# A change to a kernel

A Trainium2 kernel in Tile. Each change is traced through the code before it is run; then its result is given, and at the end why.

## The inputs

From the reference program:

~~~python
D_MODEL = 1024
BATCH = 1
SEQ = 2048
DEPTH = 1
HEAD_DIM = 64
SB_HEADS = 8
SB_WIDTH = SB_HEADS * HEAD_DIM
DIFF_HEADS = 4
DIFF_QK_WIDTH = DIFF_HEADS * 2 * HEAD_DIM
DIFF_V_DIM = 2 * HEAD_DIM
DIFF_WIDTH = DIFF_HEADS * DIFF_V_DIM
BLOCK_Q = 128
NORM_EPS = 1e-6
SPLIT_SIZES = (SB_WIDTH, SB_WIDTH, SB_WIDTH, SB_WIDTH,
               DIFF_QK_WIDTH, DIFF_QK_WIDTH, DIFF_WIDTH, DIFF_WIDTH,
               D_MODEL, D_MODEL)
IN_COLS = sum(SPLIT_SIZES)
kernel_name = "stickbreak_diffattn_gated_hybrid"
_drawn_inputs = setup_inputs
def setup_inputs(seed: int = 0) -> dict:
    key = jax.random.key(seed)
    ks = jax.random.split(key, 14)
    f32 = jnp.float32
    nrm = lambda k, shape, s: jax.random.normal(k, shape, f32) * s
    return {
        "x": nrm(ks[0], (BATCH, SEQ, D_MODEL), 1.0),
        "pre_norm_g": 1.0 + nrm(ks[1], (DEPTH, D_MODEL), 0.02),
        "w_in": nrm(ks[2], (DEPTH, D_MODEL, IN_COLS), D_MODEL ** -0.5),
        "b_gate": nrm(ks[3], (DEPTH, 2 * D_MODEL), 0.02),
        "lambda_q1": nrm(ks[4], (DEPTH, HEAD_DIM), 0.1),
        "lambda_k1": nrm(ks[5], (DEPTH, HEAD_DIM), 0.1),
        "lambda_q2": nrm(ks[6], (DEPTH, HEAD_DIM), 0.1),
        "lambda_k2": nrm(ks[7], (DEPTH, HEAD_DIM), 0.1),
        "subln_g": 1.0 + nrm(ks[8], (DEPTH, DIFF_V_DIM), 0.02),
        "w_o_sb": nrm(ks[9], (DEPTH, SB_WIDTH, D_MODEL), SB_WIDTH ** -0.5),
        "w_o_diff": nrm(ks[10], (DEPTH, DIFF_WIDTH, D_MODEL), DIFF_WIDTH ** -0.5),
        "w_out": nrm(ks[11], (DEPTH, D_MODEL, D_MODEL), D_MODEL ** -0.5),
        "post_norm_g": 1.0 + nrm(ks[12], (DEPTH, D_MODEL), 0.02),
    }
def setup_inputs(seed=0):
    import zlib
    import numpy as np
    out = dict(_drawn_inputs(seed))
    spreads = {}
    factors = {'b_gate': 8.0,
     'lambda_k1': 3.14,
     'lambda_q2': 3.304,
     'subln_g': 4.951,
     'post_norm_g': 4.086}
    for name, (base, spread) in spreads.items():
        noise = np.random.default_rng([zlib.crc32(name.encode()), seed]).standard_normal(out[name].shape)
        drawn = base * np.exp(spread * noise) if base else spread * noise
        out[name] = __import__('jax').numpy.asarray(drawn.astype(out[name].dtype))
    for name, factor in factors.items():
        out[name] = (out[name] * factor).astype(out[name].dtype)
    return out
~~~

## The kernel

This version passes the check below.

~~~python
from contextlib import ExitStack
import concourse.bass as bass
import concourse.tile as tile
from concourse import mybir
from concourse.masks import make_identity
from concourse._compat import with_exitstack
F32 = mybir.dt.float32
F32R = mybir.dt.float32r
BF16 = mybir.dt.bfloat16
I32 = mybir.dt.int32
AF = mybir.ActivationFunctionType
ALU = mybir.AluOpType
AX = mybir.AxisListType
PSUM = bass.MemoryType.PSUM
DRAM = bass.MemoryType.DRAM
P = 128
S = 2048
DM = 1024
NC = DM // P
HALF = 1024
CH = 512
CQ = 256
NPAIR = 4
NDIFF = 4
EPS = 1e-6
LATER = 50
LATER_AV = 200
LEAD = 1
SIDES = ((2, 2, 2, 2, 2, 2, 2, 6), (2, 2, 2, 2, 2, 2, 2, 6))
SCALE = 0.125
LAMBDA_INIT = 0.2
SLOPES = [2.0 ** (-8.0 * (h + 1) / NDIFF) for h in range(NDIFF)]
BIG = 1e30
OFF = dict(sb_q=0, sb_k=512, sb_v=1024, sb_z=1536, df_q=2048, df_k=2560, df_v=3072, df_z=3584, g=4096)
def key_chunks(L):
    out, c = [], 0
    while L - c > 0:
        rest = L - c
        w = min(CH, rest)
        if CH < rest < CH + 256:
            w = rest - 256
        out.append((c, w))
        c += w
    return out
@with_exitstack
def hybrid_layer(ctx: ExitStack, tc: tile.TileContext, x, pre_g, w_in, b_gate, lq1, lk1, lq2, lk2, subln_g, w_o_sb, w_o_df, w_out, post_g, out):
    nc = tc.nc
    x2, out2, w2 = x[0], out[0], w_in[0]
    const = ctx.enter_context(tc.tile_pool(name="const", bufs=1))
    dram = ctx.enter_context(tc.tile_pool(name="dram", bufs=1, space=DRAM))
    hpool = ctx.enter_context(tc.tile_pool(name="hpool", bufs=2))
    small = ctx.enter_context(tc.tile_pool(name="small", bufs=4))
    psS = ctx.enter_context(tc.tile_pool(name="psS", bufs=3, space=PSUM))
    psT = ctx.enter_context(tc.tile_pool(name="psT", bufs=2, space=PSUM))
    psO = ctx.enter_context(tc.tile_pool(name="psO", bufs=1, space=PSUM))
    psP = ctx.enter_context(tc.tile_pool(name="psP", bufs=2, space=PSUM))
    ident = const.tile([P, P], F32, name="ident")
    make_identity(nc, ident)
    identb = const.tile([P, P], BF16, name="identb")
    nc.vector.tensor_copy(identb, ident)
    maskb = const.tile([P, P], BF16, name="maskb")
    nc.gpsimd.memset(maskb, 0.0)
    nc.gpsimd.affine_select(maskb, maskb, pattern=[[-1, P]], compare_op=ALU.is_gt, fill=-BIG, base=0, channel_multiplier=1)
    tc.cur_priority += 1000
    gpre = const.tile([P, NC], F32, name="gpre")
    bg = const.tile([P, 16], F32, name="bg")
    sg08 = const.tile([P, 1], F32, name="sg08")
    with nc.allow_non_contiguous_dma(reason="small vectors"):
        with tc.high_priority():
            nc.sync.dma_start(gpre, pre_g[0].rearrange("(c p) -> p c", p=P))
        nc.sync.dma_start(bg, b_gate[0].rearrange("(c p) -> p c", p=P))
        nc.sync.dma_start(sg08, subln_g[0].rearrange("(p o) -> p o", o=1))
    nc.vector.tensor_scalar_mul(sg08, sg08, 1.0 - LAMBDA_INIT)
    lv = const.tile([P, 4, 64], F32, name="lv")
    for i, a in enumerate((lq1, lk1, lq2, lk2)):
        nc.sync.dma_start(lv[:, i, :], a.to_broadcast((P, 64)))
    ls = const.tile([P, 8], F32, name="ls")
    lscr = const.tile([P, 64], F32, name="lscr")
    for i in range(2):
        nc.vector.tensor_tensor_reduce(lscr, lv[:, 2 * i, :], lv[:, 2 * i + 1, :], scale=1.0, scalar=0.0, op0=ALU.mult, op1=ALU.add, accum_out=ls[:, i:i + 1])
    nc.scalar.activation(ls[:, 2:4], ls[:, 0:2], AF.Sigmoid)
    nc.scalar.activation(ls[:, 4:6], ls[:, 0:2], AF.Sigmoid, scale=-1.0)
    nc.vector.reciprocal(ls[:, 4:6], ls[:, 4:6])
    nc.vector.tensor_mul(ls[:, 2:4], ls[:, 2:4], ls[:, 4:6])
    neglam = const.tile([P, 1], F32, name="neglam")
    nc.vector.tensor_sub(neglam, ls[:, 3:4], ls[:, 2:3])
    nc.vector.tensor_scalar_add(neglam, neglam, -LAMBDA_INIT)
    tc.cur_priority -= 1000
    k_dram = [dram.tile([P, HALF], F32R, name=f"k_dram{i}") for i in range(16)]
    v_dram = [dram.tile([P, 8, P], F32R, name=f"v_dram{i}") for i in range(8)]
    vd_dram = [dram.tile([P, 8, 2 * P], F32R, name=f"vd_dram{i}") for i in range(NDIFF)]
    zb_dram = [dram.tile([P, S], F32, name=f"zb_dram{i}") for i in range(NPAIR)]
    z_dram = [dram.tile([P, S], F32, name=f"z_dram{i}") for i in range(NDIFF)]
    g_dram = [dram.tile([P, S], F32, name=f"g_dram{i}") for i in range(16)]
    uh_dram = [dram.tile([P, S], F32R, name=f"uh_dram{i}") for i in range(8)]
    ul_dram = [dram.tile([P, S], F32R, name=f"ul_dram{i}") for i in range(8)]
    vcarry = const.tile([P, NPAIR], F32, name="vcarry")
    nc.vector.memset(vcarry, 0.0)
    def rsqrt(v, n, name):
        y = small.tile([P, 8], I32, name=f"{name}_y", tag="rs_y")[:, :n]
        t = small.tile([P, 8], F32, name=f"{name}_t", tag="rs_t")[:, :n]
        nc.vector.tensor_scalar(y, v.bitcast(I32), 1, None, ALU.logical_shift_right)
        nc.vector.tensor_scalar(y, y, -1.0, 1597463007.0, ALU.mult, ALU.add)
        yf = y.bitcast(F32)
        for _ in range(4):
            nc.vector.tensor_mul(t, yf, yf)
            nc.vector.scalar_tensor_tensor(t, t, -0.5, v, ALU.mult, ALU.mult)
            nc.vector.scalar_tensor_tensor(yf, t, 1.5, yf, ALU.add, ALU.mult)
        return yf
    class lane:
        def __init__(self, off):
            self.off = off
        def __enter__(self):
            tc.cur_priority = tc.cur_priority + self.off
        def __exit__(self, *e):
            tc.cur_priority = tc.cur_priority - self.off
    def copy(dst, src):
        nc.sync.dma_start(dst.bitcast(F32), src.bitcast(F32))
    def split_w(src, hi, lo, name):
        raw = wpool.tile(list(hi.shape), F32, name=name, tag="raw")
        nc.sync.dma_start(raw, src)
        nc.gpsimd.tensor_scalar(hi, raw, 1.0, 0.0, ALU.mult, ALU.add)
        nc.vector.tensor_sub(lo, raw, hi.bitcast(F32))
    def load_w(col, name):
        hi = wpool.tile([P, 8, P], F32R, name=f"{name}_hi", tag="w_hi")
        lo = wpool.tile([P, 8, P], F32R, name=f"{name}_lo", tag="w_lo")
        src = w2[:, col:col + P].rearrange("(c p) n -> p c n", p=P)
        for k in range(2):
            cs = slice(4 * k, 4 * k + 4)
            split_w(src[:, cs, :], hi[:, cs, :], lo[:, cs, :], f"{name}_raw{k}")
        return hi, lo
    def mm3(ps, w, r, cs):
        n, last = 0, 3 * len(cs) - 1
        for c in cs:
            for a, b in ((w[0], r[0]), (w[0], r[1]), (w[1], r[0])):
                nc.tensor.matmul(ps, a[:, c, :], b[:, c, :], start=n == 0, stop=n == last)
                n += 1
    BUFS = {"K": 3, "V": 3, "Q": 8, "row": 4, "Th": 2, "Tl": 2, "vt": 1, "dv": 1, "zs": 3, "u": 2, "o": 1}
    apool = None
    def T(shape, dt, name, tag):
        return apool.tile(shape, dt, name=name, tag=tag, bufs=BUFS[tag])
    hT = {}
    def build_h(hf, gl):
        t0 = hf * HALF + gl * CH
        ss = small.tile([P, 8], F32, name=f"xss_{hf}_{gl}", tag="xss")
        xs = []
        sqs = [T([P, CH], F32, f"xsq_{hf}_{gl}_{m}", ("vt", "dv")[m]) for m in range(2)]
        for r2 in range(2):
            xt = T([P, 2, DM], F32, f"x_{hf}_{gl}_{r2}", "K" if gl and r2 else "V")
            for k in range(2):
                r = 2 * r2 + k
                nc.sync.dma_start(xt[:, k, :], x2[t0 + r * P:t0 + (r + 1) * P, :])
                for m in range(2):
                    nc.scalar.activation(sqs[m], xt[:, k, m * CH:(m + 1) * CH], AF.Square, accum_out=ss[:, 4 * m + r:4 * m + r + 1])
                xs.append(xt[:, k, :])
        v = small.tile([P, 4], F32, name=f"xv_{hf}_{gl}", tag="xv")
        nc.vector.tensor_add(v, ss[:, 0:4], ss[:, 4:8])
        nc.vector.tensor_scalar(v, v, 1.0 / DM, EPS, ALU.mult, ALU.add)
        rstd = rsqrt(v, 4, f"xr_{hf}_{gl}")
        for r in range(4):
            nc.vector.tensor_scalar_mul(xs[r], xs[r], rstd[:, r:r + 1])
        hh = hpool.tile([P, NC, CH], F32R, name=f"hh_{hf}_{gl}", tag="hh")
        hl = hpool.tile([P, NC, CH], F32R, name=f"hl_{hf}_{gl}", tag="hl")
        for c in range(NC):
            pool, tag = ((psP, "pj"), (psS, "S"))[c % 2]
            ps = pool.tile([P, CH], F32, name=f"hps_{hf}_{gl}_{c}", tag=tag)
            with lane(LATER):
                for r in range(4):
                    nc.tensor.transpose(ps[:, r * P:(r + 1) * P], xs[r][:, c * P:(c + 1) * P], ident)
            nc.scalar.activation(hh[:, c, :], ps, AF.Copy, scale=gpre[:, c:c + 1])
            nc.vector.scalar_tensor_tensor(hl[:, c, :], ps, gpre[:, c:c + 1], hh[:, c, :].bitcast(F32), ALU.mult, ALU.subtract)
        hT[hf, gl] = (hh, hl)
    def proj_ps(w, hf, gl, name):
        ps = psP.tile([P, CH], F32, name=name, tag="pj")
        with lane(LATER):
            mm3(ps, w, hT[hf, gl], range(NC))
        return ps
    def proj_k(st, col, hf, idx, name):
        w = load_w(col, f"{name}_w")
        ka = T([P, S], F32R, f"{name}_a", "K")
        kb = T([P, S], F32R, f"{name}_b", "K")
        st["K"] = ka, kb
        if hf:
            copy(ka[:, :HALF], k_dram[idx])
            copy(kb[:, :HALF], k_dram[idx + 1])
        for gl in range(2):
            ps = proj_ps(w, hf, gl, f"{name}_ps{gl}")
            cs = slice(hf * HALF + gl * CH, hf * HALF + (gl + 1) * CH)
            nc.scalar.activation(ka[0:64, cs], ps[0:64], AF.Copy)
            nc.vector.tensor_sub(ka[64:128, cs], ps[0:64], ka[0:64, cs].bitcast(F32))
            nc.scalar.activation(kb[64:128, cs], ps[64:128], AF.Copy)
            nc.vector.tensor_sub(kb[0:64, cs], ps[64:128], kb[64:128, cs].bitcast(F32))
            yield
        if not hf:
            copy(k_dram[idx], ka[:, :HALF])
            copy(k_dram[idx + 1], kb[:, :HALF])
    def proj_q(st, col, hf, scale, name):
        w = load_w(col, f"{name}_w")
        q = st["Q"] = [[None, None], [None, None]]
        for gl in range(2):
            ps = proj_ps(w, hf, gl, f"{name}_ps{gl}")
            q1s = [T([P, CH], F32R, f"{name}_1_{gl}_{hd}", "Q") for hd in range(2)]
            q2 = T([P, CH], F32R, f"{name}_2_{gl}", "Q")
            for hd in range(2):
                own, other = (slice(0, 64), slice(64, 128)) if hd == 0 else (slice(64, 128), slice(0, 64))
                q1 = q1s[hd]
                nc.scalar.activation(q1[own], ps[own], AF.Copy, scale=scale)
                if scale == 1.0:
                    nc.vector.tensor_sub(q2[own], ps[own], q1[own].bitcast(F32))
                else:
                    nc.vector.scalar_tensor_tensor(q2[own], ps[own], scale, q1[own].bitcast(F32), ALU.mult, ALU.subtract)
                copy(q1[other], q1[own])
                q[hd][gl] = (q1, q2[own])
            yield
    def proj_z(hf, gl, w, name):
        ps = proj_ps(w, hf, gl, name)
        sg = T([P, CH], F32, f"{name}_sg", "dv")
        nc.scalar.activation(sg, ps, AF.Sigmoid)
        zs = T([P, CH], F32, f"{name}_zs", "zs")
        nc.vector.tensor_mul(zs, ps, sg)
        return zs
    def side(hf):
        def z(d):
            w = load_w(OFF["df_z"] + d * P, f"zd{hf}{d}_w")
            for gl in range(2):
                t0 = hf * HALF + gl * CH
                zs = proj_z(hf, gl, w, f"zd{hf}{d}{gl}")
                nc.sync.dma_start(z_dram[d][:, t0:t0 + CH], zs)
                yield
        def g(k):
            w = load_w(OFF["g"] + k * P, f"g{hf}{k}_w")
            for gl in range(2):
                t0 = hf * HALF + gl * CH
                ps = proj_ps(w, hf, gl, f"g{hf}{k}{gl}")
                zs = T([P, CH], F32, f"g{hf}{k}{gl}_s", "zs")
                nc.scalar.activation(zs, ps, AF.Identity, bias=bg[:, k:k + 1])
                nc.sync.dma_start(g_dram[k][:, t0:t0 + CH], zs)
                yield
        return [z(d) for d in range(NDIFF)] + [g(k) for k in range(16)]
    def sb_project(p, hf):
        n = f"s{hf}{p}"
        st = {}
        def v():
            w = load_w(OFF["sb_v"] + p * P, f"{n}v_w")
            V = st["V"] = [T([P, 16, P], F32R, f"{n}v_{hd}", "V") for hd in range(2)]
            if hf:
                for hd in range(2):
                    copy(V[hd][:, 0:8, :], v_dram[2 * p + hd])
            for gl in range(2):
                ps = proj_ps(w, hf, gl, f"{n}v_ps{gl}")
                vt = T([P, CH], F32, f"{n}vt{gl}", "vt")
                nc.scalar.activation(vt, ps, AF.Copy)
                dv = T([P, CH], F32, f"{n}dv{gl}", "dv")
                nc.vector.tensor_sub(dv[:, 0:1], vcarry[:, p:p + 1], vt[:, 0:1])
                nc.vector.tensor_sub(dv[:, 1:], vt[:, 0:CH - 1], vt[:, 1:])
                nc.vector.tensor_copy(vcarry[:, p:p + 1], vt[:, CH - 1:])
                pt = psP.tile([P, 4, P], F32, name=f"{n}vps{gl}", tag="pj")
                with lane(LATER):
                    for b in range(4):
                        nc.tensor.transpose(pt[:, b, :], dv[:, b * P:(b + 1) * P], ident)
                b0 = hf * 8 + gl * 4
                for hd in range(2):
                    hi, lo = (slice(0, 64), slice(64, 128)) if hd == 0 else (slice(64, 128), slice(0, 64))
                    src = pt[:, :, hd * 64:(hd + 1) * 64]
                    nc.scalar.activation(V[hd][:, b0:b0 + 4, hi], src, AF.Copy)
                    nc.vector.tensor_sub(V[hd][:, b0:b0 + 4, lo], src, V[hd][:, b0:b0 + 4, hi].bitcast(F32))
                yield
            if not hf:
                for hd in range(2):
                    copy(v_dram[2 * p + hd], V[hd][:, 0:8, :])
        def z():
            w = load_w(OFF["sb_z"] + p * P, f"{n}z_w")
            for gl in range(2):
                t0 = hf * HALF + gl * CH
                zs = proj_z(hf, gl, w, f"{n}z{gl}")
                nc.sync.dma_start(zb_dram[p][:, t0:t0 + CH], zs)
                yield
        return [proj_q(st, OFF["sb_q"] + p * P, hf, 1.0, f"{n}q"), proj_k(st, OFF["sb_k"] + p * P, hf, 2 * p, f"{n}k"), v(), z()], st
    def store_u(u, idx, t0, name):
        uh = T([P, CH], F32R, f"{name}_uh", "Th")
        ul = T([P, CH], F32R, f"{name}_ul", "Tl")
        nc.scalar.activation(uh, u, AF.Copy)
        nc.vector.tensor_sub(ul, u, uh.bitcast(F32))
        copy(uh_dram[idx][:, t0:t0 + CH], uh)
        copy(ul_dram[idx][:, t0:t0 + CH], ul)
    def load_z(z, t0, name):
        zt = T([P, CH], F32, name, "zs")
        nc.sync.dma_start(zt, z[:, t0:t0 + CH])
        return zt
    def qk(ps, K, q, qs, c0, ww, hd, last=True):
        own = slice(64 * hd, 64 * hd + 64)
        nc.tensor.matmul(ps[:, :ww], q[0][:, qs], K[:, c0:c0 + ww], start=True, stop=False)
        nc.tensor.matmul(ps[:, :ww], q[1][:, qs], K[own, c0:c0 + ww], start=False, stop=last)
    def sb_group(p, hf, hd, gl, K, V, q, u):
        n = f"a{hf}{p}{hd}{gl}"
        G = 2 * hf + gl
        O = psO.tile([P, CH], F32, name=f"{n}_O", tag="O")
        prev = None
        for kc in range(G, -1, -1):
            R = T([P, 4, CH], F32, f"{n}_R{kc}", "row")
            for r in range(4):
                w = P * (r + 1) if kc == G else CH
                ww = max(w, 256)
                qs = slice(r * P, (r + 1) * P)
                ps = psS.tile([P, CH], F32, name=f"{n}_S{kc}{r}", tag="S")
                qk(ps, K, q, qs, kc * CH, ww, hd, kc != G)
                if kc == G:
                    nc.tensor.matmul(ps[:, qs], identb, maskb, start=False, stop=True)
                if r % 2 == 0:
                    bg_ = T([P, 4, CH], F32, f"{n}_b{kc}{r}", "row")
                b, g = bg_[:, 2 * (r % 2), :w], bg_[:, 2 * (r % 2) + 1, :w]
                nc.scalar.activation(b, ps[:, :w], AF.Sigmoid, scale=SCALE)
                nc.scalar.activation(g, ps[:, :w], AF.Sigmoid, scale=-SCALE)
                init = 0.0 if kc == G else prev[:, r, 0:1]
                nc.vector.tensor_tensor_scan(R[:, r, :w][:, ::-1], g[:, ::-1], b[:, ::-1], init, ALU.mult, ALU.subtract)
            prev = R
            for j in range(4):
                r0 = j if kc == G else 0
                pt = psT.tile([P, CH], F32, name=f"{n}_T{kc}{j}", tag="T")
                for r in range(r0, 4):
                    nc.tensor.transpose(pt[:, r * P:(r + 1) * P], R[:, r, j * P:(j + 1) * P], ident)
                hi = T([P, CH], F32R, f"{n}_h{kc}{j}", "Th")
                lo = T([P, CH], F32R, f"{n}_l{kc}{j}", "Tl")
                c0, m0 = r0 * P, min(r0 * P, 256)
                if m0 < c0:
                    nc.gpsimd.memset(hi[:, m0:c0].bitcast(F32), 0.0)
                    nc.gpsimd.memset(lo[:, m0:c0].bitcast(F32), 0.0)
                nc.scalar.activation(hi[:, c0:], pt[:, c0:], AF.Copy)
                nc.vector.tensor_sub(lo[:, c0:], pt[:, c0:], hi[:, c0:].bitcast(F32))
                lhs = V[:, kc * 4 + j, :]
                with lane(LATER_AV):
                    nc.tensor.matmul(O[:, m0:], lhs, hi[:, m0:], start=kc == G and j == 0, stop=False)
                    nc.tensor.matmul(O[:, m0:], lhs, lo[:, m0:], start=False, stop=kc == 0 and j == 3)
            yield 0.7 if kc == G else 1
        own, other = (slice(0, 64), slice(64, 128)) if hd == 0 else (slice(64, 128), slice(0, 64))
        nc.scalar.activation(u[own], O[other], AF.Copy)
        nc.vector.tensor_add(u[own], O[own], u[own])
    def sb_attend(p, hf, st):
        us = [T([P, CH], F32, f"u{hf}{p}{gl}", "u") for gl in range(2)]
        for hd in range(2):
            for gl in range(2):
                yield from sb_group(p, hf, hd, gl, st["K"][hd], st["V"][hd], st["Q"][hd][gl], us[gl])
        for gl in range(2):
            t0 = hf * HALF + gl * CH
            zt = load_z(zb_dram[p], t0, f"uz{hf}{p}{gl}")
            nc.vector.tensor_mul(us[gl], us[gl], zt)
            store_u(us[gl], p, t0, f"us{hf}{p}{gl}")
    def df_project(d, hf):
        n = f"d{hf}{d}"
        st = {}
        def v():
            w = load_w(OFF["df_v"] + d * P, f"{n}v_w")
            V = st["V"] = [None, None]
            if hf:
                V[0] = T([P, 8, 2 * P], F32R, f"{n}V0", "V")
                copy(V[0], vd_dram[d])
            V[hf] = T([P, 8, 2 * P], F32R, f"{n}V1", "V")
            for gl in range(2):
                ps = proj_ps(w, hf, gl, f"{n}v_ps{gl}")
                vt = T([P, CH], F32, f"{n}vt{gl}", "vt")
                nc.scalar.activation(vt, ps, AF.Copy)
                pt = psP.tile([P, 4, P], F32, name=f"{n}vps{gl}", tag="pj")
                with lane(LATER):
                    for b in range(4):
                        nc.tensor.transpose(pt[:, b, :], vt[:, b * P:(b + 1) * P], ident)
                bs = slice(gl * 4, gl * 4 + 4)
                nc.scalar.activation(V[hf][:, bs, 0:P], pt, AF.Copy)
                nc.vector.tensor_sub(V[hf][:, bs, P:2 * P], pt, V[hf][:, bs, 0:P].bitcast(F32))
                yield
            if not hf:
                copy(vd_dram[d], V[0])
        return [proj_q(st, OFF["df_q"] + d * P, hf, SCALE, f"{n}q"), proj_k(st, OFF["df_k"] + d * P, hf, 8 + 2 * d, f"{n}k"), v()], st
    def df_block(d, hf, ii, st, bm, o, ss, l1):
        n = f"f{hf}{d}"
        K, V, Q = st["K"], st["V"], st["Q"]
        i = 8 * hf + ii
        L = P * (i + 1)
        gl, qs = ii // 4, slice((ii % 4) * P, (ii % 4 + 1) * P)
        base = S - P - P * i
        rows = []
        l2 = small.tile([P, 1], F32, name=f"{n}_l2_{ii}", tag="dl2")
        for m in range(2):
            row = T([P, S], F32, f"{n}_row{m}_{ii}", "row")
            mx = small.tile([P, 8], F32, name=f"{n}_mx{m}_{ii}", tag="mx")
            ck = key_chunks(L)
            for ci, (c0, w) in enumerate(ck):
                ps = psS.tile([P, CH], F32, name=f"{n}_S{ii}{m}{ci}", tag="S")
                qk(ps, K[m], Q[m][gl], qs, c0, max(w, 256), m)
                nc.vector.tensor_tensor_reduce(row[:, c0:c0 + w], ps[:, :w], bm[:, base + c0:base + c0 + w], scale=1.0, scalar=-3e38, op0=ALU.add, op1=ALU.max, accum_out=mx[:, ci:ci + 1])
            nc.vector.tensor_reduce(mx[:, 7:8], mx[:, :len(ck)], axis=AX.X, op=ALU.max, negate=True)
            nc.scalar.activation(row[:, :L], row[:, :L], AF.Exp, bias=mx[:, 7:8], accum_out=l1[:, ii:ii + 1] if m == 0 else l2)
            rows.append(row)
        nc.vector.reciprocal(l2, l2)
        nc.vector.scalar_tensor_tensor(l2, l1[:, ii:ii + 1], l2, neglam, ALU.mult, ALU.mult)
        nc.vector.scalar_tensor_tensor(rows[0][:, :L], rows[1][:, :L], l2, rows[0][:, :L], ALU.mult, ALU.add)
        O = psO.tile([P, CH], F32, name=f"{n}_O{ii}", tag="O")
        for j0 in range(0, i + 1, 4):
            nb = min(4, i + 1 - j0)
            pt = psT.tile([P, CH], F32, name=f"{n}_T{ii}{j0}", tag="T")
            for b in range(nb):
                nc.tensor.transpose(pt[:, b * P:(b + 1) * P], rows[0][:, (j0 + b) * P:(j0 + b + 1) * P], ident)
            hi = T([P, CH], F32R, f"{n}_h{ii}{j0}", "Th")
            lo = T([P, CH], F32R, f"{n}_l{ii}{j0}", "Tl")
            nc.scalar.activation(hi[:, :nb * P], pt[:, :nb * P], AF.Copy)
            nc.vector.tensor_sub(lo[:, :nb * P], pt[:, :nb * P], hi[:, :nb * P].bitcast(F32))
            for b in range(nb):
                j = j0 + b
                rhs = V[j // 8][:, j % 8, :]
                nc.tensor.matmul(O[:, :2 * P], hi[:, b * P:(b + 1) * P], rhs, start=j == 0, stop=False)
                nc.tensor.matmul(O[:, :2 * P], lo[:, b * P:(b + 1) * P], rhs, start=False, stop=j == i)
        oo = o[:, ii % 4, :]
        nc.scalar.activation(oo, O[:, P:2 * P], AF.Copy)
        nc.vector.tensor_add(oo, O[:, 0:P], oo)
        sq = T([P, P], F32, f"{n}_sq{ii}", "vt")
        nc.vector.tensor_tensor_reduce(sq, oo, oo, scale=1.0, scalar=0.0, op0=ALU.mult, op1=ALU.add, accum_out=ss[:, ii:ii + 1])
    def df_attend(d, hf, st):
        n = f"f{hf}{d}"
        bm = T([P, S], F32, f"{n}_bm", "row")
        bi = bm.bitcast(I32)
        nc.gpsimd.iota(bi, pattern=[[1, S]], base=P - S, channel_multiplier=-1)
        nc.gpsimd.tensor_scalar(bm, bi, SLOPES[d], 0.0, ALU.mult, ALU.add)
        nc.gpsimd.affine_select(bm, bm, pattern=[[-1, S]], compare_op=ALU.is_ge, fill=-BIG, base=S - P, channel_multiplier=1)
        ss = small.tile([P, 8], F32, name=f"{n}_ss", tag="dss")
        l1 = small.tile([P, 8], F32, name=f"{n}_l1", tag="dl1")
        for gl in range(2):
            o = T([P, 4, P], F32, f"{n}_o{gl}", "o")
            for ii in range(4 * gl, 4 * gl + 4):
                df_block(d, hf, ii, st, bm, o, ss, l1)
                yield 8 * hf + ii + 1
            t0 = hf * HALF + gl * CH
            g4 = slice(4 * gl, 4 * gl + 4)
            v = small.tile([P, 4], F32, name=f"{n}_v{gl}", tag="dv_")
            nc.vector.tensor_mul(v, l1[:, g4], l1[:, g4])
            nc.vector.tensor_scalar_mul(v, v, EPS)
            nc.vector.scalar_tensor_tensor(v, ss[:, g4], 1.0 / P, v, ALU.mult, ALU.add)
            rstd = rsqrt(v, 4, f"{n}_r{gl}")
            pt = psT.tile([P, CH], F32, name=f"{n}_UT{gl}", tag="T")
            for b in range(4):
                nc.vector.tensor_scalar_mul(o[:, b, :], o[:, b, :], rstd[:, b:b + 1])
                nc.tensor.transpose(pt[:, b * P:(b + 1) * P], o[:, b, :], ident)
            u = T([P, CH], F32, f"{n}_u{gl}", "u")
            zt = load_z(z_dram[d], t0, f"{n}_z{gl}")
            nc.vector.scalar_tensor_tensor(u, pt, sg08, zt, ALU.mult, ALU.mult)
            store_u(u, 4 + d, t0, f"{n}us{gl}")
    def load_wo():
        tiles = []
        for m in range(2):
            lo = hpool.tile([P, NC, CH], F32R, name=f"wol{m}", tag="hl")
            hi = hpool.tile([P, NC, CH], F32R, name=f"woh{m}", tag="hh")
            cs = slice(m * CH, (m + 1) * CH)
            for c in range(NC):
                src = (w_o_sb, w_o_df)[c // 4][0][(c % 4) * P:(c % 4 + 1) * P, cs]
                split_w(src, hi[:, c, :], lo[:, c, :], f"wo_raw{m}{c}")
            tiles.append((hi, lo))
        return tiles
    def load_wout():
        out_ = []
        for m in range(2):
            parts = [[], []]
            for k in range(2):
                tag = (("K", "V"), ("row", "row"))[m][k]
                lo = T([P, 4, CH], F32R, f"wtl{m}{k}", tag)
                hi = T([P, 4, CH], F32R, f"wth{m}{k}", tag)
                for c in range(4):
                    r = (4 * k + c) * P
                    split_w(w_out[0][r:r + P, m * CH:(m + 1) * CH], hi[:, c, :], lo[:, c, :], f"wt_raw{m}{k}{c}")
                parts[0].append(hi)
                parts[1].append(lo)
            out_.append(parts)
        return out_
    def load_u(q):
        t0 = q * CQ
        uh = T([P, NC, CQ], F32R, f"uh{q}", "K")
        ul = T([P, NC, CQ], F32R, f"ul{q}", "V")
        for e in range(8):
            copy(uh[:, e, :], uh_dram[e][:, t0:t0 + CQ])
            copy(ul[:, e, :], ul_dram[e][:, t0:t0 + CQ])
        return uh, ul
    def merge(q, wo):
        U = load_u(q)
        t0 = q * CQ
        if q % 2:
            mh, ml = ([T([P, 2, CQ], F32R, f"m{q}{part}{k}", "Q") for k in range(4)] for part in range(2))
        else:
            mh, ml = ([wpool.tile([P, 4, CQ], F32R, name=f"m{q}{part}{k}", tag=("w_hi", "w_lo")[part]) for k in range(2)] for part in range(2))
        mh, ml = ([t[:, c, :] for t in ts_ for c in range(t.shape[1])] for ts_ in (mh, ml))
        for db in range(8):
            n = f"y{q}{db}"
            w = [t[:, :, (db % 4) * P:(db % 4 + 1) * P] for t in wo[db // 4]]
            ps = psP.tile([P, 2, CQ], F32, name=n, tag="pj")
            gt = T([P, 2, CQ], F32, f"{n}g", "zs")
            for br in range(2):
                nc.sync.dma_start(gt[:, br, :], g_dram[8 * br + db][:, t0:t0 + CQ])
                with lane(LATER):
                    mm3(ps[:, br, :], w, U, range(4 * br, 4 * br + 4))
            nc.scalar.activation(gt, gt, AF.Sigmoid)
            nc.vector.tensor_mul(gt, ps, gt)
            nc.gpsimd.tensor_add(gt[:, 0, :], gt[:, 0, :], gt[:, 1, :])
            nc.scalar.activation(mh[db], gt[:, 0, :], AF.Copy)
            nc.vector.tensor_sub(ml[db], gt[:, 0, :], mh[db].bitcast(F32))
        return mh, ml
    def finish(q, M, wt, pgb):
        t0 = q * CQ
        for tb in range(CQ // P):
            rs = slice(t0 + tb * P, t0 + (tb + 1) * P)
            ss = small.tile([P, 2], F32, name=f"oss{q}{tb}", tag="oss")
            xrs, ors = [], []
            for m in range(2):
                cs = slice(m * CH, (m + 1) * CH)
                xr = T([P, CH], F32, f"xr{q}{tb}{m}", "Th")
                nc.sync.dma_start(xr, x2[rs, cs])
                ps = psS.tile([P, CH], F32, name=f"o{q}{tb}{m}", tag="S")
                i = 0
                for c in range(NC):
                    for a, b in ((0, 0), (0, 1), (1, 0)):
                        nc.tensor.matmul(ps, M[a][c][:, tb * P:(tb + 1) * P], wt[m][b][c // 4][:, c % 4, :], start=i == 0, stop=i == 3 * NC - 1)
                        i += 1
                sq = T([P, CH], F32, f"osq{q}{tb}{m}", "vt")
                orow = T([P, CH], F32, f"or{q}{tb}{m}", "Tl")
                nc.scalar.activation(sq, ps, AF.Square, accum_out=ss[:, m:m + 1])
                nc.scalar.activation(orow, ps, AF.Copy)
                xrs.append(xr)
                ors.append(orow)
            v = small.tile([P, 1], F32, name=f"ov{q}{tb}", tag="ov")
            nc.vector.tensor_add(v, ss[:, 0:1], ss[:, 1:2])
            nc.vector.tensor_scalar(v, v, 1.0 / DM, EPS, ALU.mult, ALU.add)
            rstd = rsqrt(v, 1, f"orr{q}{tb}")
            for m in range(2):
                nc.vector.scalar_tensor_tensor(ors[m], ors[m], rstd, pgb[m], ALU.mult, ALU.mult)
                nc.gpsimd.tensor_add(xrs[m], xrs[m], ors[m])
                nc.sync.dma_start(out2[rs, m * CH:(m + 1) * CH], xrs[m])
    with tc.tile_pool(name="wpool", bufs=2, reuse_waits="tile") as wpool, tc.tile_pool(name="att", bufs=1, reuse_waits="tile") as apool:
        build_h(0, 0)
        build_h(0, 1)
        heads = [(hf, sb, i) for hf in range(2) for sb in (1, 0) for i in range(4)]
        project = lambda hf, sb, i: (sb_project if sb else df_project)(i, hf)
        def run(steps):
            for f in steps:
                for _ in f:
                    pass
        steps, st = project(*heads[0])
        run(steps)
        sides = side(0)
        for k, (hf, sb, i) in enumerate(heads):
            nxt = heads[k + 1] if k + 1 < len(heads) else None
            turn = nxt and nxt[0] != hf
            fill = [sides.pop(0) for _ in range(SIDES[hf][k % 8])]
            after, st2 = [], None
            if nxt and not turn:
                steps, st2 = project(*nxt)
                fill += steps if sb else steps[:1]
                after = [] if sb else steps[1:]
            total = 8 * hf + 4.8 if sb else sum(range(8 * hf + 1, 8 * hf + 9))
            n_fill, done, at = 2 * len(fill), 0, 0.0
            def stream():
                for f in fill:
                    yield from f
            fs = stream()
            for w in (sb_attend if sb else df_attend)(i, hf, st):
                at += w
                while done < n_fill and done < LEAD + n_fill * at / total:
                    done += 1
                    next(fs, None)
            for _ in fs:
                pass
            run(after)
            if turn:
                assert not sides
                for gl in range(2):
                    build_h(1, gl)
                steps, st2 = project(*nxt)
                run(steps)
                sides = side(1)
            st = st2
        assert not sides
        wo = load_wo()
        M = merge(0, wo)
        wt = load_wout()
        pgb = [T([P, CH], F32, f"pgb{m}", "u") for m in range(2)]
        for m in range(2):
            nc.sync.dma_start(pgb[m], post_g[:, m * CH:(m + 1) * CH].to_broadcast((P, CH)))
        for q in range(S // CQ):
            M2 = merge(q + 1, wo) if q + 1 < S // CQ else None
            finish(q, M, wt, pgb)
            M = M2
_INS = ["x", "pre_norm_g", "w_in", "b_gate", "lambda_q1", "lambda_k1", "lambda_q2", "lambda_k2", "subln_g", "w_o_sb", "w_o_diff", "w_out", "post_norm_g"]
_OUTS = [((1, 2048, 1024), "float32")]
def kernel(**inputs):
    import numpy as _np
    import concourse.bacc as _bacc
    import concourse.tile as _tile
    from concourse import mybir as _mybir
    from concourse.bass_utils import run_bass_kernel_spmd as _run
    nc = _bacc.Bacc("TRN2", target_bir_lowering=False, num_devices=1)
    arrays, args = {}, []
    for name in _INS:
        a = _np.ascontiguousarray(inputs[name])
        arrays[f"in_{name}_dram"] = a
        args.append(nc.dram_tensor(f"in_{name}_dram", a.shape, _mybir.dt.from_np(a.dtype), kind="ExternalInput").ap())
    for i, (shape, dtype) in enumerate(_OUTS):
        dt = _mybir.dt.from_np(_np.dtype(dtype))
        args.append(nc.dram_tensor(f"out_{i}_dram", shape, dt, kind="ExternalOutput").ap())
    with _tile.TileContext(nc) as tc:
        hybrid_layer(tc, *args)
    r = _run(nc, [arrays], core_ids=[0])
    got = tuple(r.results[0][f"out_{i}_dram"] for i in range(len(_OUTS)))
    return got[0]
~~~

## The check

Each version is built for the chip and then run in the instruction-level simulator with its race detector on. The run must end, and the outputs must be finite and agree with the reference within bounds. A version can fail by a data race, a semaphore race, a deadlock, NaN or inf, wrong values, a read of memory that it has not written, or a refusal by the build. The simulator fills memory that was never written with NaN and refuses most reads of bytes that still belong to an earlier tile. Tile gives a tile its slot at its first write; tiles of one tag take their slots in the order in which the code first writes them, while other ready work may be reordered; a deadlock over slots is found when the kernel is built. The race detector takes semaphore waits and drains, with what follows from them, as order. Queue order serves between TensorE's matmuls and transposes, except in the row-tile case below; on another engine it does not order a compute instruction's write after an earlier compute instruction's read, whatever the distance. It also counts as data races, when nothing orders them, two engines on one PSUM bank and 32-partition quadrant, reads included; two matmuls from different row tiles of one tiling mode into one bank and quadrant; and two Pool instructions in which different Q7 cores both read or both write the same 16 partitions, the cores being counted from each operand's start partition. A wait on an engine's compute instruction covers its earlier compute instructions. Most reads of SBUF or PSUM bytes last written under another tensor's name are refused, padding included.

## Change 1, to the kernel above

~~~diff
--- before.py
+++ after.py
@@ -140,13 +140,13 @@
     def T(shape, dt, name, tag):
         return apool.tile(shape, dt, name=name, tag=tag, bufs=BUFS[tag])
     hT = {}
-    def build_h(hf, gl):
+    def load_x(hf, gl, tags):
         t0 = hf * HALF + gl * CH
         ss = small.tile([P, 8], F32, name=f"xss_{hf}_{gl}", tag="xss")
         xs = []
         sqs = [T([P, CH], F32, f"xsq_{hf}_{gl}_{m}", ("vt", "dv")[m]) for m in range(2)]
         for r2 in range(2):
-            xt = T([P, 2, DM], F32, f"x_{hf}_{gl}_{r2}", "K" if gl and r2 else "V")
+            xt = T([P, 2, DM], F32, f"x_{hf}_{gl}_{r2}", tags[r2])
             for k in range(2):
                 r = 2 * r2 + k
                 nc.sync.dma_start(xt[:, k, :], x2[t0 + r * P:t0 + (r + 1) * P, :])
@@ -159,6 +159,8 @@
         rstd = rsqrt(v, 4, f"xr_{hf}_{gl}")
         for r in range(4):
             nc.vector.tensor_scalar_mul(xs[r], xs[r], rstd[:, r:r + 1])
+        return xs
+    def build_h(hf, gl, xs):
         hh = hpool.tile([P, NC, CH], F32R, name=f"hh_{hf}_{gl}", tag="hh")
         hl = hpool.tile([P, NC, CH], F32R, name=f"hl_{hf}_{gl}", tag="hl")
         for c in range(NC):
@@ -530,16 +532,23 @@
                 nc.gpsimd.tensor_add(xrs[m], xrs[m], ors[m])
                 nc.sync.dma_start(out2[rs, m * CH:(m + 1) * CH], xrs[m])
     with tc.tile_pool(name="wpool", bufs=2, reuse_waits="tile") as wpool, tc.tile_pool(name="att", bufs=1, reuse_waits="tile") as apool:
-        build_h(0, 0)
-        build_h(0, 1)
+        for gl in range(2):
+            build_h(0, gl, load_x(0, gl, ("V", "KV"[gl])))
         heads = [(hf, sb, i) for hf in range(2) for sb in (1, 0) for i in range(4)]
         project = lambda hf, sb, i: (sb_project if sb else df_project)(i, hf)
         def run(steps):
             for f in steps:
                 for _ in f:
                     pass
+        def by_chunk(a, b):
+            for _ in range(2):
+                for f in (a, b):
+                    next(f)
+                    yield
+            for f in (a, b):
+                next(f, None)
         steps, st = project(*heads[0])
-        run(steps)
+        run([by_chunk(*steps[:2]), *steps[2:]])
         sides = side(0)
         for k, (hf, sb, i) in enumerate(heads):
             nxt = heads[k + 1] if k + 1 < len(heads) else None
@@ -552,6 +561,9 @@
                 after = [] if sb else steps[1:]
             total = 8 * hf + 4.8 if sb else sum(range(8 * hf + 1, 8 * hf + 9))
             n_fill, done, at = 2 * len(fill), 0, 0.0
+            if turn:
+                fill[-2:] = [by_chunk(*fill[-2:])]
+                x0 = load_x(1, 0, "VV")
             def stream():
                 for f in fill:
                     yield from f
@@ -566,10 +578,10 @@
             run(after)
             if turn:
                 assert not sides
-                for gl in range(2):
-                    build_h(1, gl)
+                build_h(1, 0, x0)
+                build_h(1, 1, load_x(1, 1, "KV"))
                 steps, st2 = project(*nxt)
-                run(steps)
+                run([by_chunk(*steps[:2]), *steps[2:]])
                 sides = side(1)
             st = st2
         assert not sides
~~~

### Trace

1. The diff, hunk by hunk.
- `build_h` becomes `load_x(hf, gl, tags)`, with the x tile's tag now `tags[r2]`. It touches tags K, V, vt, dv, and small tags xss, xv, rs_y, rs_t.
- `return xs` ends `load_x`. The new `build_h(hf, gl, xs)` keeps hh, hl, the transposes into pj/S, and `hT`.
- The first calls become `build_h(0, gl, load_x(0, gl, ("V", "KV"[gl])))`.
- `by_chunk(a, b)` is a new generator that alternates two two-step generators. It is used for q and k of heads[0].
- At the turn, the last two fill items are paired and `x0 = load_x(1, 0, "VV")` is emitted before head 7's attention.
- After that attention come `build_h(1, 0, x0)`, `build_h(1, 1, load_x(1, 1, "KV"))`, and paired q, k for heads[8].

2. Names across the split. Does the new `build_h` still need `t0`, `ss` or `rstd`? Its body reads `xs`, `gpre`, `ident`, `hf`, `gl`, `hh`, `hl`; none of the three appears. `load_x` uses `t0`, `ss`, `sqs`, `tags`, all set inside it. `xs` gets four views: r2=0 gives k=0,1 and r2=1 gives k=0,1, as `xs[r][:, c * P:(c + 1) * P]` needs for r 0..3. The tags index well: `"VV"[1]` is V, `"KV"[0]` is K, `"KV"[1]` is V.

3. Start-up slots. gl=0 takes V, K; gl=1 takes V, V. That makes three V tiles for 3 slots and one K tile of 3. x is [P, 2, 1024] fp32, 8192 bytes; K tiles are [P, 2048] and V tiles [P, 16, 128], also 8192 bytes, so no tag grows. heads[0] then needs two K slots: two were never taken. Its two V tiles follow the transposes that read x in code order, so their slots come free. The start is sound.

4. `by_chunk`, run by hand on q and k. Trip 0: `next(q)` loads q's weights, projects gl=0, yields; `next(k)` loads k's weights, writes ka and kb columns 0..511, yields. Trip 1: `next(q)` and `next(k)` do gl=1, columns 512..1023. Then `next(f, None)` on each: q ends; k leaves its loop and, for hf=0, runs `copy(k_dram[idx], ka[:, :HALF])` and its partner. Could those copies be lost? No, the third `next` executes them before the generator returns. `st["Q"]` and `st["K"]` are set on the first `next`, before attention reads them. There are four yields, and `run` ignores their value.

5. Weight slots under pairing. The w_hi and w_lo tags have bufs=2. q's pair takes one slot of each, k's the other. Can k's gl=0 need something that q still holds? Between them they hold exactly two of each tag; neither asks for a third. The next loader is v's, first written after q's gl=1 matmuls in the code, and those depend only on `hT`, q's weights and a pj bank. `raw` tiles die after `split_w`'s Pool and Vector reads. No cycle forms.

6. PSUM and Q under pairing. Each `proj_ps` takes a pj tile (bufs 2) whose readers are the activations and subtractions of that same step, emitted before the yield; no pj tile waits on a later step. The accumulation groups are whole: `mm3` issues 24 matmuls, start at n=0, stop at n=23, all into one fresh tile. Two open groups never share a bank, which the Trainium skill's PSUM page gives as the danger of a second `first_mm`. Q: 3 tiles per gl, 6 in all of 8. For heads[8], six slots were head 7's, whose readers all precede.

7. Fill counts at the turn, k=7. `SIDES[0][7]` is 6, so fill is six generators and `n_fill` = 12, computed before the replacement. `fill[-2:] = [by_chunk(*fill[-2:])]` evaluates the right side first, giving g(14) and g(15); fill then has five entries yielding 2·4 + 4 = 12. The counter matches, and `for _ in fs` drains any tail. Sides consumed total 14 + 6 = 20, so `assert not sides` holds. On the last head nxt is None, `turn` is None and the block is skipped, so `x0` is never needed there.

8. x0 held through attention. Is there room in V? Head 7 is a differential head with hf=0: `V[hf]` is its one V tile. x0 takes two more, three in total. Head 6's V slot frees after `df_attend` of head 6, emitted earlier. Does anything in head 7's span first write a further V tile? The fill is z/g generators only, using w, raw, pj, zs (z also dv); `df_attend` with its `df_block` uses row, Th, Tl, vt, u, o, zs. `steps` for the next half are not projected until after. So nothing that frees the V slots x0 takes waits behind x0.

9. The one-buffer scratch tags, vt and dv, as a deadlock question. `load_x` first writes both in row r=0 and last writes them in r=3; its Squares depend only on x DMA. Before it, `after` of k=6 wrote vt in df v(); its transposes are emitted. Afterwards `df_block`'s `sq` takes vt, which needs only the Squares to finish. dv's later users come after the turn. Fine even if the scheduler overlaps them, because the first-write order is the code's order. rs_y and rs_t have four slots, and `rstd` is consumed by the four multiplies in `load_x` itself, so the later `rsqrt` in `df_attend` can get its slots.

10. After attention. `build_h(1, 0, x0)` reads views whose tiles stay allocated until their last accessor, here the transposes. hh and hl (bufs 2) reuse half 0's slots; their last readers are side projections already drained by `for _ in fs`. `load_x(1, 1, "KV")`: K has head 7's ka, kb plus one slot from head 6; V gets head 7's V slot or one of x0's. Neither waits on a later instruction. heads[8] then writes two K and two V tiles, their earlier readers all emitted. `copy(ka[:, :HALF], k_dram[idx])` reads DRAM written by step 4's copies, under the same tile.

11. Data order and values. x0 is written by sync DMA, read by ScalarE Square, and scaled in place on Vector: write after read across engines, tracked per tile by the framework. No wait is written or removed by hand, no new operand kind appears, and the partitions are 0..127 throughout. The arithmetic per tile is unchanged; `vcarry` is still updated gl=0 then gl=1 in v(), which is not paired.

12. Weighing. The riskiest new access is x0 living in two of the three V slots across head 7's attention. It closes on `V[hf] = T([P, 8, 2 * P], ...)` being that head's only V tile and on the turn branch projecting nothing before the attention ends. The paired weights fill their two slots exactly without asking for a third. No fault was found; the forecast is a pass.

Verdict before the run: it passes the check (chance of passing: 91 in 100).

### Result

The version passed the check.

## Why change 1 passed

A near version deadlocked:

~~~text
DeadlockException: Deadlock detected!
Tile s10k_a_7931 (needed by I-7933, InstDMACopy from kernel.py::118) is waiting for a slot of tag 'K' of pool 'att' (bufs=3); all of that tag's slots are held by d03k_a_6655, d03k_b_6656, x_1_1_0_6840.
Tile x_1_1_1_6847 (needed by I-6848, InstDMACopy from kernel.py::152) is waiting for a slot of tag 'V' of pool 'att' (bufs=3); all of that tag's slots are held by d03V1_6727, x_1_0_0_6800, x_1_0_1_6807.
Tile f03_sq0_6917 (needed by I-6918, InstCustomDveAnt from kernel.py::417) is waiting for a slot of tag 'vt' of pool 'att' (bufs=1); all of that tag's slots are held by xsq_1_1_0_6838.
[cut]
~~~

From that version to this one:

~~~diff
--- before.py
+++ after.py
@@ -564,5 +564,5 @@
             if turn:
                 fill[-2:] = [by_chunk(*fill[-2:])]
-                xs = [load_x(1, 0, "VV"), load_x(1, 1, "KV")]
+                x0 = load_x(1, 0, "VV")
             def stream():
                 for f in fill:
@@ -579,6 +579,6 @@
             if turn:
                 assert not sides
-                for gl in range(2):
-                    build_h(1, gl, xs[gl])
+                build_h(1, 0, x0)
+                build_h(1, 1, load_x(1, 1, "KV"))
                 steps, st2 = project(*nxt)
                 run([by_chunk(*steps[:2]), *steps[2:]])
~~~

The easiest place to break is `x0 = load_x(1, 0, "VV")`, written before head 7's attention. Tag V has 3 slots. Head 7 is differential with `hf` 0, so its only V tile is the one from `V[hf] = T([P, 8, 2 * P], ...)`. The two x tiles fill the rest, one slot having come free when head 6's attention was already written. `df_block` and the fill take no V, so both x loads can run. Their Squares finish and release vt, which has one slot and which `sq` in `df_block` needs next.

The near version also wrote `load_x(1, 1, "KV")` there. Its first x tile took the third K slot and `xsq_1_1_0` took vt. Its second, `x_1_1_1`, then needed a fourth V slot: the message lists `d03V1`, `x_1_0_0` and `x_1_0_1` as holders. `d03V1` is freed only by the attention, whose `f03_sq0` waits for the vt slot that `xsq_1_1_0` holds until the Squares of `x_1_1_1`. That is a cycle.

The passing version calls `load_x(1, 1, "KV")` after the attention and after `build_h(1, 0, x0)`, so every holder's last reader is already written. The deciding rule, slots given in first-write order and kept until the last access, comes from the check and the message.

On a chip. No chip run of this version is shown, and a pass in the simulator leaves that open.

The trace in hindsight. Step 8 decided it: one V tile of head 7 plus two of `x0` make three of three, with no further V writer until the attention ends. Step 9 supplies the other half, vt being written from r=0 to r=3 and depending on the x DMA. Step 10 places the second load after the readers that free its slots. The trace did not spell out that a blocked x tile would hold vt against `sq`, but its count shows no x tile of `x0` is blocked. The pass settles the doubts over the paired weights and the 12 fill yields in the simulator.

To carry over. When a load is moved ahead of a block that keeps slots, count each tag it takes against the tiles live across that block, one-slot scratch tags included: a load stuck halfway holds its scratch against the block that must finish first.
